# A change to a kernel

A Trainium2 kernel in Tile. Each change is traced through the code before it is run; then its result is given, and at the end why.

## The reference

~~~python
import numpy as np
def setup_inputs():
    batch, m, k, n = 16, 512, 512, 512
    return {
        "a": np.random.randn(batch, k, m).astype(np.float32),
        "b": np.random.randn(batch, n, k).astype(np.float32),
    }
def reference(a: np.ndarray, b: np.ndarray) -> np.ndarray:
    return np.matmul(a.transpose(0, 2, 1), b.transpose(0, 2, 1)).astype(np.float32)
import numpy as _np_drawn
_drawn = setup_inputs
def setup_inputs():
    _np_drawn.random.seed(27415084)
    return _drawn()
~~~

## The kernel

This version passes the check below.

~~~python
from contextlib import ExitStack
import concourse.bass as bass
import concourse.tile as tile
from concourse import bass_utils, mybir
from concourse.masks import make_identity
from concourse._compat import with_exitstack
@with_exitstack
def kernel_body(
    ctx: ExitStack,
    tc: tile.TileContext,
    a: bass.AP,
    b: bass.AP,
    out: bass.AP,
):
    nc = tc.nc
    P = 128
    B, K, M = a.shape
    _, N, _ = b.shape
    KO = K // P
    KJ = KO // 2
    MO = M // P
    NO = N // P
    assert B % 2 == 0
    f32 = mybir.dt.float32
    cdt = mybir.dt.bfloat16
    a_v = a.rearrange("b (ki ko) m -> b ki ko m", ko=KO)
    b_v = b.rearrange("b (ni no) k -> b ni no k", no=NO)
    out_v = out.rearrange("b (mi mo) n -> b mi mo n", mo=MO)
    LOADS = 4
    OUTS = 7
    LAG = 5
    with tc.tile_critical():
        sb = lambda name, shape, dt: ctx.enter_context(nc.sbuf_tensor(name, shape, dt))
        ps = lambda name, shape, dt: ctx.enter_context(nc.psum_tensor(name, shape, dt))
        sem = lambda name: ctx.enter_context(nc.semaphore(name))
        a_sb = [sb(f"a_sb{s}", [P, KO, M], f32) for s in range(LOADS)]
        b_sb = [sb(f"b_sb{s}", [P, NO, K], f32) for s in range(LOADS)]
        o_sb = [sb(f"o_sb{s}", [P, MO, N], f32) for s in range(OUTS)]
        a_bf = [sb(f"a_bf{s}", [P, KO, M], cdt) for s in range(2)]
        b_bf = [sb(f"b_bf{s}", [P, NO, K], cdt) for s in range(2)]
        bt_sb = [sb(f"bt_sb{s}", [P, KJ, N], f32) for s in range(2)]
        identity = sb("identity", [P, P], f32)
        bt_ps = [ps(f"bt_ps{s}", [P, KJ, NO, P], f32) for s in range(2)]
        o_ps = [ps(f"o_ps{s}", [P, N], f32) for s in range(MO)]
        a_in = [sem(f"a_in{s}") for s in range(LOADS)]
        b_in = [sem(f"b_in{s}") for s in range(LOADS)]
        o_out = [sem(f"o_out{s}") for s in range(OUTS)]
        turned = sem("turned")
        summed = sem("summed")
        id_go = sem("id_go")
        bc_go = sem("bc_go")
        bt_go = sem("bt_go")
        ac_go = sem("ac_go")
        oa_go = sem("oa_go")
        od_go = sem("od_go")
        def transposes(pe, x, y):
            w = b_bf[x][:].bitcast(f32).rearrange("p no (pk j) -> p no j pk", j=KJ)
            for j in range(KJ):
                for no in range(NO):
                    last = pe.transpose(bt_ps[y][:, j, no, :], w[:, no, j, :], identity[:])
            last.then_inc(turned, 1)
        def take(pe, s):
            pe.wait_ge(s, 1).then_inc(s, -1)
        def matmuls(pe, x, y, waits):
            a_r = a_bf[x][:].rearrange("p rk (pm rm) -> p rk rm pm", rm=MO)
            bt_h = bt_sb[y][:].bitcast(cdt).rearrange("p j (n h) -> p j h n", h=2)
            for rm in range(MO):
                waits(rm)
                for rk in range(KO):
                    last = pe.matmul(
                        o_ps[rm][:],
                        a_r[:, rk, rm, :],
                        bt_h[:, rk // 2, rk % 2, :],
                        start=(rk == 0),
                        stop=(rk == KO - 1),
                    )
                last.then_inc(summed, 1)
        with nc.Block() as block:
            @block.sync
            def _(sp):
                for i in range(B + LAG):
                    s, use = i % LOADS, i // LOADS
                    if i < B:
                        if use:
                            sp.wait_ge(turned, i - LOADS + 1)
                        sp.dma_start(b_sb[s][:], b_v[i]).then_inc(b_in[s], 16)
                        if use:
                            sp.wait_ge(summed, MO * (i - LOADS) + 1)
                        sp.dma_start(a_sb[s][:], a_v[i]).then_inc(a_in[s], 16)
                    j = i - LAG
                    if j >= 0:
                        if j + 1 < B:
                            sp.wait_ge(summed, MO * (j + 2))
                        else:
                            sp.wait_ge(oa_go, 4)
                            sp.wait_ge(od_go, 4)
                        sp.dma_start(out_v[j], o_sb[j % OUTS][:]).then_inc(o_out[j % OUTS], 16)
                for s in range(OUTS):
                    sp.wait_ge(o_out[s], 16 * len(range(s, B, OUTS)))
            @block.gpsimd
            def _(pool):
                pool.memset(identity[:], 0.0).then_inc(id_go, 1)
                pool.wait_ge(id_go, 1)
                pool.affine_select(
                    out=identity[:],
                    in_=identity[:],
                    compare_op=mybir.AluOpType.not_equal,
                    fill=1.0,
                    base=0,
                    pattern=[[-1, P]],
                    channel_multiplier=1,
                ).then_inc(id_go, 1)
            @block.vector
            def _(dve):
                def cast(i):
                    dve.wait_ge(b_in[i % LOADS], 16 * (i // LOADS + 1))
                    dve.tensor_copy(b_bf[i % 2][:], b_sb[i % LOADS][:]).then_inc(bc_go, 1)
                def turn(i):
                    dve.wait_ge(turned, i + 1)
                    dve.tensor_copy(
                        bt_sb[i % 2][:].rearrange("p j (ni no) -> p j ni no", no=NO),
                        bt_ps[i % 2][:].rearrange("p j no ni -> p j ni no"),
                    ).then_inc(bt_go, 1)
                cast(0)
                cast(1)
                turn(0)
                for i in range(B):
                    if i + 1 < B:
                        turn(i + 1)
                    if i >= OUTS:
                        dve.wait_ge(o_out[i % OUTS], 16 * (i // OUTS))
                    for rm in (0, 2):
                        dve.wait_ge(summed, MO * i + rm + 1)
                        dve.tensor_copy(o_sb[i % OUTS][:, rm, :], o_ps[rm][:]).then_inc(od_go, 1)
                        if rm == 0 and i + 2 < B:
                            cast(i + 2)
            @block.scalar
            def _(act):
                def cast(i):
                    act.wait_ge(a_in[i % LOADS], 16 * (i // LOADS + 1))
                    act.copy(a_bf[i % 2][:], a_sb[i % LOADS][:]).then_inc(ac_go, 1)
                cast(0)
                for i in range(B):
                    if i + 1 < B:
                        cast(i + 1)
                    if i >= OUTS:
                        act.wait_ge(o_out[i % OUTS], 16 * (i // OUTS))
                    for rm in (1, 3):
                        act.wait_ge(summed, MO * i + rm + 1)
                        act.copy(o_sb[i % OUTS][:, rm, :], o_ps[rm][:]).then_inc(oa_go, 1)
            @block.tensor
            def _(pe):
                def steady(rm):
                    take(pe, (od_go, oa_go)[rm % 2])
                def first(rm):
                    pass
                def last(rm):
                    pe.wait_ge((od_go, oa_go)[rm % 2], 1 + rm // 2)
                def multiply(x, y, waits):
                    take(pe, bt_go)
                    take(pe, ac_go)
                    matmuls(pe, x, y, waits)
                def turn(x):
                    take(pe, bc_go)
                    transposes(pe, x, x)
                pe.wait_ge(id_go, 2)
                turn(0)
                turn(1)
                multiply(0, 0, first)
                turn(0)
                multiply(1, 1, steady)
                with pe.Fori(0, (B - 4) // 2) as _i:
                    turn(1)
                    multiply(0, 0, steady)
                    turn(0)
                    multiply(1, 1, steady)
                multiply(0, 0, steady)
                turn(1)
                multiply(1, 1, last)
_INS = ['a', 'b']
_OUTS = [((16, 512, 512), 'float32')]
def kernel(**inputs):
    import numpy as _np
    import concourse.bacc as _bacc
    import concourse.tile as _tile
    from concourse import mybir as _mybir
    from concourse.bass_utils import run_bass_kernel_spmd as _run
    nc = _bacc.Bacc("TRN2", target_bir_lowering=False, num_devices=1)
    arrays, args = {}, []
    for name in _INS:
        a = _np.ascontiguousarray(inputs[name])
        if a.dtype.kind in "iu":
            a = a.astype(_np.int64)
        arrays[f"in_{name}_dram"] = a
        args.append(nc.dram_tensor(f"in_{name}_dram", a.shape, _mybir.dt.from_np(a.dtype), kind="ExternalInput").ap())
    for i, (shape, dtype) in enumerate(_OUTS):
        dt = _mybir.dt.from_np(_np.dtype(dtype))
        args.append(nc.dram_tensor(f"out_{i}_dram", shape, dt, kind="ExternalOutput").ap())
    with _tile.TileContext(nc) as tc:
        kernel_body(tc, *args)
    r = _run(nc, [arrays], core_ids=[0])
    got = tuple(r.results[0][f"out_{i}_dram"] for i in range(len(_OUTS)))
    return got[0]
~~~

## The check

Each version is built for the chip and then run in the instruction-level simulator with its race detector on. The run must end, and the outputs must be finite and agree with the reference within bounds. A version can fail by a data race, a semaphore race, a deadlock, NaN or inf, wrong values, a read of memory that it has not written, or a refusal by the build. The simulator fills memory that was never written with NaN and refuses most reads of bytes that still belong to an earlier tile. Tile gives a tile its slot at its first write; tiles of one tag take their slots in the order in which the code first writes them, while other ready work may be reordered; a deadlock over slots is found when the kernel is built. The race detector takes semaphore waits and drains, with what follows from them, as order. Queue order serves between TensorE's matmuls and transposes, except in the row-tile case below; on another engine it does not order a compute instruction's write after an earlier compute instruction's read, whatever the distance. It also counts as data races, when nothing orders them, two engines on one PSUM bank and 32-partition quadrant, reads included; two matmuls from different row tiles of one tiling mode into one bank and quadrant; and two Pool instructions in which different Q7 cores both read or both write the same 16 partitions, the cores being counted from each operand's start partition. A wait on an engine's compute instruction covers its earlier compute instructions. Most reads of SBUF or PSUM bytes last written under another tensor's name are refused, padding included.

## Change 1, to the kernel above

~~~diff
--- before.py
+++ after.py
@@ -51,6 +51,7 @@
         bc_go = sem("bc_go")
         bt_go = sem("bt_go")
         ac_go = sem("ac_go")
+        ac2_go = sem("ac2_go")
         oa_go = sem("oa_go")
         od_go = sem("od_go")
         def transposes(pe, x, y):
@@ -89,11 +90,12 @@
                         sp.dma_start(a_sb[s][:], a_v[i]).then_inc(a_in[s], 16)
                     j = i - LAG
                     if j >= 0:
-                        if j + 1 < B:
+                        if j + 2 < B:
                             sp.wait_ge(summed, MO * (j + 2))
                         else:
-                            sp.wait_ge(oa_go, 4)
-                            sp.wait_ge(od_go, 4)
+                            sp.wait_ge(summed, MO * (B - 1))
+                            for s in (oa_go, od_go):
+                                sp.wait_ge(s, 2 * (j + 3 - B))
                         sp.dma_start(out_v[j], o_sb[j % OUTS][:]).then_inc(o_out[j % OUTS], 16)
                 for s in range(OUTS):
                     sp.wait_ge(o_out[s], 16 * len(range(s, B, OUTS)))
@@ -121,11 +123,12 @@
                         bt_sb[i % 2][:].rearrange("p j (ni no) -> p j ni no", no=NO),
                         bt_ps[i % 2][:].rearrange("p j no ni -> p j ni no"),
                     ).then_inc(bt_go, 1)
+                dve.sem_inc(od_go, 2)
                 cast(0)
                 cast(1)
                 turn(0)
                 for i in range(B):
-                    if i + 1 < B:
+                    if i + 2 < B:
                         turn(i + 1)
                     if i >= OUTS:
                         dve.wait_ge(o_out[i % OUTS], 16 * (i // OUTS))
@@ -134,26 +137,34 @@
                         dve.tensor_copy(o_sb[i % OUTS][:, rm, :], o_ps[rm][:]).then_inc(od_go, 1)
                         if rm == 0 and i + 2 < B:
                             cast(i + 2)
+                    if i + 2 == B:
+                        turn(i + 1)
+                        s = (i + 1) % LOADS
+                        dve.wait_ge(a_in[s], 16 * ((i + 1) // LOADS + 1))
+                        dve.tensor_copy(
+                            a_bf[(i + 1) % 2][:, KO // 2:, :], a_sb[s][:, KO // 2:, :]
+                        ).then_inc(ac2_go, 1)
             @block.scalar
             def _(act):
-                def cast(i):
+                def cast(i, part=slice(None)):
                     act.wait_ge(a_in[i % LOADS], 16 * (i // LOADS + 1))
-                    act.copy(a_bf[i % 2][:], a_sb[i % LOADS][:]).then_inc(ac_go, 1)
+                    act.copy(a_bf[i % 2][:, part, :], a_sb[i % LOADS][:, part, :]).then_inc(ac_go, 1)
+                act.sem_inc(oa_go, 2)
                 cast(0)
                 for i in range(B):
-                    if i + 1 < B:
+                    if i + 2 < B:
                         cast(i + 1)
                     if i >= OUTS:
                         act.wait_ge(o_out[i % OUTS], 16 * (i // OUTS))
                     for rm in (1, 3):
                         act.wait_ge(summed, MO * i + rm + 1)
                         act.copy(o_sb[i % OUTS][:, rm, :], o_ps[rm][:]).then_inc(oa_go, 1)
+                    if i + 2 == B:
+                        cast(i + 1, slice(0, KO // 2))
             @block.tensor
             def _(pe):
                 def steady(rm):
                     take(pe, (od_go, oa_go)[rm % 2])
-                def first(rm):
-                    pass
                 def last(rm):
                     pe.wait_ge((od_go, oa_go)[rm % 2], 1 + rm // 2)
                 def multiply(x, y, waits):
@@ -165,17 +176,14 @@
                     transposes(pe, x, x)
                 pe.wait_ge(id_go, 2)
                 turn(0)
-                turn(1)
-                multiply(0, 0, first)
-                turn(0)
-                multiply(1, 1, steady)
-                with pe.Fori(0, (B - 4) // 2) as _i:
+                with pe.Fori(0, B // 2 - 1) as _i:
                     turn(1)
                     multiply(0, 0, steady)
                     turn(0)
                     multiply(1, 1, steady)
                 multiply(0, 0, steady)
                 turn(1)
+                pe.wait_ge(ac2_go, 1)
                 multiply(1, 1, last)
 _INS = ['a', 'b']
 _OUTS = [((16, 512, 512), 'float32')]
~~~

### Trace

1. The hunks in order:
- A new semaphore `ac2_go`.
- The SP tail stores (j = 14, 15) wait on `summed` 60, then on `oa_go`/`od_go` at 2 and 4.
- DVE starts with `dve.sem_inc(od_go, 2)`.
- DVE `turn(15)` moves from before the batch 14 evacuations to after them. It is followed by a copy of `a_bf[1][:, 2:, :]` from `a_sb[3]`, which increments `ac2_go`.
- The ACT `cast` gains `part`. ACT seeds `oa_go` with 2 and casts only rows 0:2 of batch 15, after evacuating batch 14.
- PE drops `first` and the peeled batches 0 and 1. The loop runs B//2-1 = 7 trips, and `pe.wait_ge(ac2_go, 1)` is added.

2. PE order with B = 16. `turn(0)` does batch 0. Trip 0 is turn 1, multiply 0, turn 2, multiply 1. Trip 3 is turn 7, multiply 6, turn 8, multiply 7. Trip 6 is turn 13, multiply 12, turn 14, multiply 13. The tail is multiply 14, turn 15, multiply 15. That makes 1 + 14 + 1 = 16 turns and 16 multiplies, with parities matching `x, y`. `bc_go` gets 16 casts (0, 1, then 2..15) against 16 takes. `bt_go` gets turn(0), turns 1..14 under `if i + 2 < B`, and turn 15 at i = 14, so 16 against 16. `ac_go` gets cast 0, casts 1..14 and the half cast 15, also 16.

3. Do the seeds admit an early overwrite of `o_ps`? `od_go` starts at 2. Batch 0 takes two (rm 0 and 2), all from the seed, and no earlier product exists. Batch 1 rm = 0 is the third take, so it needs 2 + copies ≥ 3, meaning copy 1, batch 0's rm 0. Rm = 2 needs copy 2. In a middle batch, say 7, rm = 0 is take 15 and needs copy 13, which is batch 6's rm 0. Batch 14's rm = 2 is take 30 and needs copy 28, batch 13's rm 2. `oa_go` runs the same way with rm 1 and 3. Each bank is rewritten only after its own evacuation.

4. `last` in batch 15: 30 takes have happened, so the value is 2 + c - 30. `1 + rm // 2` is 1 for rm = 0, so c ≥ 29, which is batch 14's rm 0. For rm = 2 it is 2, so c ≥ 30, batch 14's rm 2. These waits do not decrement, so 4 remain after 32 copies.

5. Can the seed be confused with copy increments? The first DVE evacuation waits `summed` ≥ 1, and that matmul comes after PE's take of `od_go`, which only the seed can have satisfied. So the seed precedes every copy increment through a wait chain, and likewise on ACT with `summed` ≥ 2. Afterwards each semaphore has one incrementing engine and one decrementing engine.

6. SP tail. j = 13 still satisfies `j + 2 < B` and waits `summed` ≥ 60. Batch 14's takes needed copies through batch 13, so `o_sb[6]` is complete. j = 14 waits `summed` ≥ 60, so all 30 takes on each semaphore are past. Then `2 * (j + 3 - B)` = 2 needs 2 + c - 30 ≥ 2, or c ≥ 30: batch 14 is evacuated on both engines. j = 15 asks for 4, so c ≥ 32. Could a decrement land beside these waits? None follows take 30, and `sp.wait_ge(summed, MO * (B - 1))` orders that take first. The name `s` is reused there, but no later line of the iteration reads it as a slot. The counts hold.

7. Moved `turn(15)`. DVE at i = 14 waits `summed` ≥ 57 and 59, evacuates, then waits `turned` ≥ 16. PE reaches turn 15 after multiply 14, whose takes need only batch 13's copies, `turn(14)` and `cast(14)`, all issued by i = 13, so neither side waits on the other in a ring. `bt_sb[1]` was last read by batch 13's matmuls, and `summed` ≥ 57 lies beyond all of those. `bt_ps[1]` is rewritten by PE after multiply 13 took `bt_go` for turn 13, so the earlier read is finished. DVE's new read of those banks is guarded by `dve.wait_ge(turned, i + 1)`, and PE does not write them again.

8. The split cast. Slot (15 % 4) = 3 and the threshold is 16 * (15 // 4 + 1) = 64; batches 3, 7, 11 and 15 load slot 3, four DMAs of 16. Both readers wait for the full count. No load follows batch 15, so `a_sb[3]` is not overwritten. ACT writes rk 0..1 and DVE writes rk 2..3 of `a_bf[1]`, which are disjoint free ranges covering all four. The old contents came from ACT's cast 13 and were read by batch 13's matmuls. DVE has passed `summed` ≥ 59 and ACT 60, so both the read and the earlier ACT write are behind them.

9. Does PE wait for both halves? `pe.wait_ge(ac2_go, 1)` covers DVE's half, and `take(pe, ac_go)` inside `multiply` covers ACT's. Could that take be met by an earlier cast? Fifteen takes have consumed casts 0..14, so only the sixteenth increment meets it. `a_r[:, rk, rm, :]` therefore reads new bytes for every rk.

10. Legality and neighbours. The new DVE copy is fp32 SBUF to bf16 SBUF, both [128, 2, 512], starting at partition 0, the same kind of cast as DVE's b cast. ACT's sliced copy is contiguous within each partition, and both slices have equal shapes. DVE's neighbour `turn(15)` writes `bt_sb[1]`, which shares nothing with `a_bf[1]`. At i = 15 DVE and ACT run no turn or cast, only evacuations: `o_sb[1]` after `o_out[1]` ≥ 32, for stores j = 1 and 8. Store 8 needs only `summed` 40. The builder's definition of `sem_inc` with a count of 2 is not printed, and the Trainium skill does not say; its use as an engine-queue increment is plain from the call.

11. Start-up. PE waits `id_go` 2, turns batch 0, then needs cast 1 for turn 1, which DVE issues before `turn(0)`. DVE's `turn(1)` waits `turned` ≥ 2, which PE reaches before multiply 0. Batch 2's turn needs `cast(2)`, issued after batch 0's rm 0 copy, and PE has already queued that product. Loads 0..3 wait on nothing. Overwriting `bt_ps[0]` for batch 2 follows multiply 0's take of `bt_go`. No stall appears.

12. Weighing: every counter balances and no unordered pair was found. The riskiest new access is DVE's write of the upper half of `a_bf[1]`; its old readers are closed by `dve.wait_ge(summed, MO * i + rm + 1)` and its new ones by `pe.wait_ge(ac2_go, 1)`. The remaining doubt is how the detector and builder treat the seeding increments. The forecast is a pass.

Verdict before the run: it passes the check (chance of passing: 87 in 100).

### Result

The version passed the check.

## Why change 1 passed

A near version failed with a semaphore race:

~~~text
SemaphoreRace: PE (I-585) waits for semaphore $120 ac_go >= 1, which can be met by Activation (I-408) (incremented it to 1) and also by DVE (I-301) (incremented it to 2): on hardware the wait may pass after either.
~~~

From that version to this one:

~~~diff
--- before.py
+++ after.py
@@ -52,4 +52,5 @@
         bt_go = sem("bt_go")
         ac_go = sem("ac_go")
+        ac2_go = sem("ac2_go")
         oa_go = sem("oa_go")
         od_go = sem("od_go")
@@ -123,4 +124,5 @@
                         bt_ps[i % 2][:].rearrange("p j no ni -> p j ni no"),
                     ).then_inc(bt_go, 1)
+                dve.sem_inc(od_go, 2)
                 cast(0)
                 cast(1)
@@ -142,5 +144,5 @@
                         dve.tensor_copy(
                             a_bf[(i + 1) % 2][:, KO // 2:, :], a_sb[s][:, KO // 2:, :]
-                        ).then_inc(ac_go, 1)
+                        ).then_inc(ac2_go, 1)
             @block.scalar
             def _(act):
@@ -148,4 +150,5 @@
                     act.wait_ge(a_in[i % LOADS], 16 * (i // LOADS + 1))
                     act.copy(a_bf[i % 2][:, part, :], a_sb[i % LOADS][:, part, :]).then_inc(ac_go, 1)
+                act.sem_inc(oa_go, 2)
                 cast(0)
                 for i in range(B):
@@ -163,12 +166,9 @@
                 def steady(rm):
                     take(pe, (od_go, oa_go)[rm % 2])
-                def first(rm):
-                    pass
                 def last(rm):
                     pe.wait_ge((od_go, oa_go)[rm % 2], 1 + rm // 2)
-                def multiply(x, y, waits, parts=1):
+                def multiply(x, y, waits):
                     take(pe, bt_go)
-                    for _ in range(parts):
-                        take(pe, ac_go)
+                    take(pe, ac_go)
                     matmuls(pe, x, y, waits)
                 def turn(x):
@@ -177,9 +177,5 @@
                 pe.wait_ge(id_go, 2)
                 turn(0)
-                turn(1)
-                multiply(0, 0, first)
-                turn(0)
-                multiply(1, 1, steady)
-                with pe.Fori(0, (B - 4) // 2) as _i:
+                with pe.Fori(0, B // 2 - 1) as _i:
                     turn(1)
                     multiply(0, 0, steady)
@@ -188,5 +184,6 @@
                 multiply(0, 0, steady)
                 turn(1)
-                multiply(1, 1, last, parts=2)
+                pe.wait_ge(ac2_go, 1)
+                multiply(1, 1, last)
 _INS = ['a', 'b']
 _OUTS = [((16, 512, 512), 'float32')]
~~~

The riskiest spot is batch 15's operand `a_bf[1]`, which two engines now fill. ACT runs `cast(i + 1, slice(0, KO // 2))` and DVE copies `a_bf[(i + 1) % 2][:, KO // 2:, :]`. PE must know that both halves are done.

Here each half has its own counter. DVE ends in `.then_inc(ac2_go, 1)`, met by `pe.wait_ge(ac2_go, 1)`. ACT increments `ac_go`, met by `take(pe, ac_go)`. Fifteen earlier takes used casts 0 to 14, so only ACT's sixteenth increment can meet the last take.

The near version sent DVE's half to `ac_go` as well and took it twice through `parts=2`. Its message says the wait `ac_go >= 1` "can be met by Activation (I-408)" and "also by DVE (I-301)". Two takes do count both halves, but the first cannot tell which engine met it. The check's text only names a semaphore race as a failure; the rule is read from the message: one wait must not be such that either of two increments that nothing orders can meet it.

The new seeds keep to it. `dve.sem_inc(od_go, 2)` and `act.sem_inc(oa_go, 2)` run on the engines that later increment those semaphores. Each engine's first evacuation also waits on `summed`, behind a take that only the seed can meet.

The trace in hindsight. The forecast was right. Steps 8 and 9 decided it: disjoint halves, old readers behind `summed` 59 and 60, and one semaphore per half. Step 5 did the same for the seeds.

Recounted: 16 turns and 16 multiplies; take k needs k - 2 copies, so take 30 needs 28; the tail stores need 30 and 32 copies; `o_out[1]` must reach 32.

Step 10 guessed at `sem_inc`, whose definition is not printed. The pass settles that the builder accepts it and that the detector accepts the seeds. How it behaves on a chip is not run.

To carry over. When a change splits one producer's work between two engines, check whether both increment the semaphore that a consumer waits on with nothing ordering them, so that one wait can be met by either; that increments and takes balance in total, or taking twice, does not cure that.
